# A change to a kernel

A Trainium2 kernel in Tile. Each change is traced through the code before it is run; then its result is given, and at the end why.

## The inputs

From the reference program:

~~~python
D_MODEL = 2048
BATCH = 1
SEQ = 256
DEPTH = 1
CHUNK = 64
N_MEM = 256
LN_EPS = 1e-5
ALPHA = (2 * DEPTH) ** 0.25
BETA = (8 * DEPTH) ** -0.25
D_LRU = D_MODEL
LRU_HEADS = 16
LRU_HEAD_DIM = D_LRU // LRU_HEADS
CONV_WIDTH = 4
LRU_C = 8.0
D_RWKV = D_MODEL
RWKV_HEAD_DIM = 64
RWKV_HEADS = D_RWKV // RWKV_HEAD_DIM
D_DECAY_LORA = 96
D_AAA_LORA = 96
D_GATE_LORA = 256
GN_EPS = 64e-5
D_RWKV_IN = 3 * D_RWKV + D_DECAY_LORA + D_AAA_LORA + D_GATE_LORA
N_IN = 2 * D_LRU + D_RWKV_IN + 2 * D_MODEL
XATTN_HEADS = 4
XATTN_HEAD_DIM = D_MODEL // XATTN_HEADS
D_FF = -(-(8 * D_MODEL) // (3 * 256)) * 256
kernel_name = 'hybrid_rglru_rwkv7_deepnorm_encoder'
_first_inputs = setup_inputs
~~~

The reference program's inputs, by name, type and shape:

~~~text
x: float32 [1, 256, 2048]
mem: float32 [1, 256, 2048]
ln_in_g: float32 [2048]
ln_in_b: float32 [2048]
w_in: float32 [1, 2048, 14784]
conv_w: float32 [1, 4, 2048]
conv_b: float32 [1, 2048]
lru_wa: float32 [1, 16, 128, 128]
lru_ba: float32 [1, 16, 128]
lru_wx: float32 [1, 16, 128, 128]
lru_bx: float32 [1, 16, 128]
lru_lambda: float32 [1, 2048]
rw_mu: float32 [1, 6592]
rw_w0: float32 [1, 2048]
rw_wB: float32 [1, 96, 2048]
rw_a0: float32 [1, 2048]
rw_aB: float32 [1, 96, 2048]
rw_gB: float32 [1, 256, 2048]
rw_kk: float32 [1, 2048]
rw_ka: float32 [1, 2048]
rw_rk: float32 [1, 32, 64]
rw_gn_g: float32 [1, 2048]
rw_gn_b: float32 [1, 2048]
w_out: float32 [1, 2048, 2048]
ln1_g: float32 [1, 2048]
ln1_b: float32 [1, 2048]
xa_wq: float32 [1, 2048, 2048]
xa_wk: float32 [1, 2048, 2048]
xa_wv: float32 [1, 2048, 2048]
xa_wo: float32 [1, 2048, 2048]
ln2_g: float32 [1, 2048]
ln2_b: float32 [1, 2048]
ffn_wg: float32 [1, 2048, 5632]
ffn_wu: float32 [1, 2048, 5632]
ffn_wd: float32 [1, 5632, 2048]
ln3_g: float32 [1, 2048]
ln3_b: float32 [1, 2048]
~~~

## The kernel

This version passes the check below.

~~~python
import math
from contextlib import ExitStack, contextmanager
from functools import partial
import numpy as np
import concourse.bass as bass
import concourse.tile as tile
from concourse import mybir
from concourse._compat import with_exitstack
F32 = mybir.dt.float32
F32R = mybir.dt.float32r
AF = mybir.ActivationFunctionType
ALU = mybir.AluOpType
AX = mybir.AxisListType
PSUM = bass.MemoryType.PSUM
P = 128
T = 256
D = 2048
NK = D // P
DFF = 5632
NF = DFF // P
NMEM = 256
XH = 4
XD = D // XH
NT = 16
NG = 4
DR = (7, 10)
PACE = (20, 28, 28, 16)
NB0, NB1 = 3, 5
XP, CP = 4, 5
ALPHA = float(2.0 ** 0.25)
LN_EPS = 1e-5
GN_EPS = 64e-5
CDEC = math.exp(-0.5)
_VEC = ["conv0", "conv1", "conv2", "conv3", "conv_b", "ba", "bx", "lam", "mu_r", "mu_k", "mu_v",
        "k_k", "k_a", "r_k", "gn_g", "gn_b", "g0", "b0", "g1", "b1", "g2", "b2"]
VO = {n: 16 * i for i, n in enumerate(_VEC)}
VO["mu_l"] = 16 * len(_VEC)
NV = VO["mu_l"] + 4
@with_exitstack
def trunk(ctx, tc, x, memT, vec, rows, consts, lruw, loraw, w_in, w_out, wq, wk, wv, wo, wgu, wd, out,
          dbg=None):
    nc = tc.nc
    dbg = dbg or {}
    def dump(name, t):
        if name in dbg:
            nc.gpsimd.dma_start(dbg[name], t)
    tc.cur_priority = 1000000
    units = [0]
    @contextmanager
    def stream(late=0):
        keep = tc.cur_priority
        tc.cur_priority = 64 * units[0] + late
        try:
            yield
        finally:
            tc.cur_priority = keep
    @contextmanager
    def ahead():
        keep = tc.cur_priority
        tc.cur_priority = 0
        try:
            yield
        finally:
            tc.cur_priority = keep
    waiting = []
    def defer(n, fn):
        waiting.append([n, fn])
    def passed(ins):
        for w in waiting:
            w[0] -= 1
        due = [w for w in waiting if w[0] <= 0]
        waiting[:] = [w for w in waiting if w[0] > 0]
        for w in due:
            with tc.issue_after(ins):
                w[1]()
    def flush():
        while waiting:
            waiting.pop(0)[1]()
    base = ctx.enter_context(tc.tile_pool(name="base", bufs=1))
    raws = ctx.enter_context(tc.tile_pool(name="raws", bufs=4))
    splits = ctx.enter_context(tc.tile_pool(name="splits", bufs=3))
    accs = [None]
    joins = [None]
    joins[0] = ctx.enter_context(tc.tile_pool(name="joins", bufs=2))
    dram = ctx.enter_context(tc.tile_pool(name="dram", bufs=1, space=bass.MemoryType.DRAM))
    vt = base.tile([P, NV], F32, name="vt")
    ct = base.tile([P, 768], F32, name="ct")
    ident = ct[:, 0:128]
    ones_blk = ct[:, 128:256]
    cmask = ct[:, 256:512]
    gmask = ct[:, 512:768].rearrange("p (o n) -> p o n", o=1)
    smask = ones_blk
    def col(name, i):
        return vt[:, VO[name] + i: VO[name] + i + 1]
    nlam = base.tile([P, 16], F32, name="nlam")
    epsl = base.tile([P, 2], F32, name="epsl")
    nc.vector.memset(epsl[:, 0:1], LN_EPS)
    nc.vector.memset(epsl[:, 1:2], GN_EPS)
    omu = base.tile([P, 52], F32, name="omu")
    oka = base.tile([P, 16], F32, name="oka")
    sp8 = base.tile([P, 16], F32, name="sp8")
    nsp8 = base.tile([P, 16], F32, name="nsp8")
    def softplus_consts(sp):
        lam = vt[:, VO["lam"]:VO["lam"] + 16]
        e = sp.tile([P, 16], F32, name="sp_e")
        z = sp.tile([P, 16], F32, name="sp_z")
        z2 = sp.tile([P, 16], F32, name="sp_z2")
        acc = sp.tile([P, 16], F32, name="sp_acc")
        nc.vector.tensor_scalar(nlam, lam, -1.0, None, ALU.mult)
        nc.vector.tensor_tensor(e, lam, nlam, ALU.max)
        nc.scalar.activation(e, e, AF.Exp, scale=-1.0)
        nc.vector.tensor_scalar(z, e, 2.0, None, ALU.add)
        nc.vector.reciprocal(z2, z)
        nc.vector.tensor_tensor(z, e, z2, ALU.mult)
        nc.vector.tensor_tensor(z2, z, z, ALU.mult)
        nc.vector.tensor_scalar(acc, z2, 1.0 / 19.0, 1.0 / 17.0, ALU.mult, ALU.add)
        for n in (15, 13, 11, 9, 7, 5, 3, 1):
            nc.vector.tensor_tensor(acc, acc, z2, ALU.mult)
            nc.vector.tensor_scalar(acc, acc, 1.0 / n, None, ALU.add)
        nc.vector.tensor_tensor(acc, acc, z, ALU.mult)
        nc.vector.tensor_scalar(acc, acc, 16.0, None, ALU.mult)
        nc.vector.tensor_scalar(z, nlam, 0.0, 8.0, ALU.max, ALU.mult)
        nc.vector.tensor_tensor(sp8, acc, z, ALU.add)
        nc.vector.tensor_scalar(nsp8, sp8, -1.0, None, ALU.mult)
    def split_half(src, hf):
        units[0] += 1
        with stream():
            raw = raws.tile([P, 1024], F32, name="raw")
            nc.sync.dma_start(raw, src[:, hf * 1024:(hf + 1) * 1024])
        with stream(16):
            h = splits.tile([P, 1024], F32R, name="wh")
            nc.scalar.copy(h, raw)
            l = splits.tile([P, 1024], F32R, name="wl")
            nc.vector.tensor_tensor(l, raw, h.bitcast(F32), ALU.subtract)
        return h, l
    both, keep = {}, []
    def wstat(src, xh, xl, acc):
        for hf in range(2):
            h, l = split_half(src, hf)
            for kk in range(8):
                k = hf * 8 + kk
                w = h[:, kk * P:(kk + 1) * P]
                nc.tensor.matmul(acc, w, both[id(xh[k])], start=(k == 0), stop=False)
            for kk in range(8):
                k = hf * 8 + kk
                mm = nc.tensor.matmul(acc[:, 0:T], l[:, kk * P:(kk + 1) * P], xh[k], start=False,
                                      stop=(k == 15))
            passed(mm.ins)
    def new_acc():
        return accs[0].tile([P, 512], F32, name="acc")
    def wtile(src, xh, xl, out=None):
        a = new_acc()
        wstat(src, xh, xl, a)
        with stream(32):
            t = joins[0].tile([P, T], F32, name="jl")
            nc.scalar.copy(t, a[:, T:2 * T])
            if out is None:
                out = joins[0].tile([P, T], F32, name="js")
            nc.vector.tensor_tensor(out, a[:, 0:T], t, ALU.add)
        return out
    def xstat(srcs, xh, xl):
        pt = [new_acc(), new_acc()]
        n = len(srcs)
        for u, src in enumerate(srcs):
            for hf in range(2):
                h, l = split_half(src, hf)
                first = u == 0 and hf == 0
                last = u == n - 1 and hf == 1
                for tt in range(2):
                    ts = slice(tt * P, (tt + 1) * P)
                    for kk in range(2):
                        k = u * 4 + hf * 2 + kk
                        w = h[:, kk * 512:(kk + 1) * 512]
                        nc.tensor.matmul(pt[tt], xh[k][:, ts], w, start=(first and kk == 0), stop=False)
                        nc.tensor.matmul(pt[tt], xl[k][:, ts], w, start=False, stop=False)
                    for kk in range(2):
                        k = u * 4 + hf * 2 + kk
                        nc.tensor.matmul(pt[tt], xh[k][:, ts], l[:, kk * 512:(kk + 1) * 512],
                                         start=False, stop=(last and kk == 1))
        return pt
    def split_to(src, h, l):
        nc.scalar.copy(h, src)
        nc.vector.tensor_tensor(l, src, h.bitcast(F32), ALU.subtract)
    def pair(pool, name, tag):
        t = pool.tile([P, 2 * T], F32R, name=name, tag=tag)
        h = t[:, 0:T]
        both[id(h)] = t
        keep.append(h)
        return h, t[:, T:2 * T]
    def pair_tiles(pool, n, tag):
        ps = [pair(pool, f"{tag}{k}", f"{tag}{k}") for k in range(n)]
        return [h for h, _ in ps], [l for _, l in ps]
    def ln_stats(st, pre, tt, nb):
        nc.vector.bn_stats(st[:, tt, nb, :], pre[:, tt, nb * 512:(nb + 1) * 512])
    def ln_rstd(small, st, tt):
        mv = small.tile([P, 2], F32, name="mv", tag=f"mv{tt}")
        nc.vector.bn_aggr(mv, st[:, tt])
        rs = small.tile([P, 1], F32, name="rs", tag=f"rs{tt}")
        nc.scalar.activation(rs, mv[:, 1:2], AF.Sqrt, bias=epsl[:, 0:1])
        nc.vector.reciprocal(rs, rs)
        nm = small.tile([P, 1], F32, name="nm", tag=f"nm{tt}")
        nc.vector.tensor_scalar(nm, mv[:, 0:1], rs, -1.0, ALU.mult, ALU.mult)
        return mv, rs, nm
    def load_sqrt(small):
        w = small.tile([P, 1], F32, name="warm")
        return nc.scalar.activation(w, epsl[:, 0:1], AF.Sqrt)
    def layer_norm(pre, st, gname, bname, psum, xh, xl, small, tags):
        mom = [ln_rstd(small, st, tt) for tt in range(2)]
        for nb in range(4):
            for tt in range(2):
                mv, rs, nm = mom[tt]
                s = pre[:, tt, nb * 512:(nb + 1) * 512]
                if tt == 0:
                    nc.vector.tensor_scalar(s, s, mv[:, 0:1], rs, ALU.subtract, ALU.mult)
                else:
                    nc.scalar.activation(s, s, AF.Identity, scale=rs, bias=nm)
            for k in range(4 * nb, 4 * nb + 4):
                pt = psum.tile([P, 512], F32, name="lnt", tag="mix")
                for tt in range(2):
                    nc.tensor.transpose(pt[:, tt * P:(tt + 1) * P], pre[:, tt, k * P:(k + 1) * P], ident)
                full = small.tile([P, T], F32, name="lnfull", tag=tags[k % len(tags)])
                if k % 4 == 1:
                    nc.scalar.activation(full, pt[:, 0:T], AF.Identity, scale=col(gname, k), bias=col(bname, k))
                else:
                    nc.vector.tensor_scalar(full, pt[:, 0:T], col(gname, k), col(bname, k), ALU.mult, ALU.add)
                nc.scalar.copy(xh[k], full)
                eng = nc.gpsimd if k % 4 == 3 else nc.vector
                eng.tensor_tensor(xl[k], full, xh[k].bitcast(F32), ALU.subtract)
    def affine_rows(pre, gi, name):
        with tc.tile_pool(name=name, bufs=2) as pool:
            for nb in range(8):
                s = slice(nb * 256, (nb + 1) * 256)
                gb = pool.tile([P, 2, 256], F32, name="gb")
                for n in range(2):
                    nc.scalar.dma_start(gb[:, n, :], rows[gi + n:gi + n + 1, s].broadcast_to([P, 256]))
                for tt in range(2):
                    nc.vector.tensor_tensor(pre[:, tt, s], pre[:, tt, s], gb[:, 0, :], ALU.mult)
                    nc.vector.tensor_tensor(pre[:, tt, s], pre[:, tt, s], gb[:, 1, :], ALU.add)
    h0_d = dram.tile([P, 2, 2048], F32, name="h0_d")
    xTh, xTl = pair_tiles(base, NK, "xT")
    ya_d = [dram.tile([P, T], F32, name=f"ya_d{k}") for k in range(NT)]
    k_d = [dram.tile([P, T], F32, name=f"k_d{k}") for k in range(NB1)]
    y_d = [dram.tile([P, T], F32, name=f"y_d{k}") for k in range(NT)]
    at = ExitStack()
    with ExitStack() as mx:
        rp = mx.enter_context(tc.tile_pool(name="recps", bufs=3, space=PSUM))
        mp = mx.enter_context(tc.tile_pool(name="mixps", bufs=3, space=PSUM))
        accs[0] = mx.enter_context(tc.tile_pool(name="accs", bufs=2, space=PSUM))
        wk1 = mx.enter_context(tc.tile_pool(name="wk1", bufs=1, side="right"))
        bx = ExitStack()
        boot = bx.enter_context(tc.tile_pool(name="boot", bufs=1))
        def mps():
            return mp.tile([P, 512], F32, name="mix", tag="mix")
        def rps():
            return rp.tile([P, 512], F32, name="rec", tag="rec")
        xt = boot.tile([P, 2, 2048], F32, name="xt")
        st = wk1.tile([P, 2, 4, 6], F32, name="st")
        with ahead():
            mraw = []
            for hf in range(2):
                tc.cur_priority = 65 + hf
                m = boot.tile([P, 8, T], F32, name=f"mraw{hf}")
                for q in range(2):
                    nc.sync.dma_start(m[:, 4 * q:4 * q + 4], memT[:, 8 * hf + 4 * q:8 * hf + 4 * q + 4, :])
                mraw.append(m)
        tc.cur_priority = 64 * XP + 1
        for tt in range(2):
            for hf in range(2):
                cs = slice(hf * 1024, (hf + 1) * 1024)
                nc.sync.dma_start(xt[:, tt, cs], x[tt * P:(tt + 1) * P, cs])
        tc.cur_priority = 64 * CP + 2
        nc.sync.dma_start(vt, vec)
        nc.sync.dma_start(ct, consts)
        tc.cur_priority = 1001000
        mTh, mTl = pair_tiles(boot, NK, "m")
        for k in range(NK):
            src = mraw[k // 8][:, k % 8, :]
            nc.scalar.copy(mTh[k], src)
            eng = nc.gpsimd if k % 4 == 3 else nc.vector
            eng.tensor_tensor(mTl[k], src, mTh[k].bitcast(F32), ALU.subtract)
        def early_key(k):
            kr = boot.tile([P, T], F32, name="kr", bufs=2)
            wtile(wk[k], mTh, mTl, out=kr)
            nc.sync.dma_start(k_d[k], kr)
        for k in range(NB0):
            early_key(k)
        for tt in range(2):
            for nb in range(4):
                ln_stats(st, xt, tt, nb)
        layer_norm(xt, st, "g0", "b0", mp, xTh, xTl, wk1, ("A", "B", "kkn", "kf"))
        for nb in range(4):
            s = slice(nb * 512, (nb + 1) * 512)
            nc.scalar.dma_start(h0_d[:, :, s], xt[:, :, s])
        for k in range(NB0, NB1):
            early_key(k)
        nc.vector.tensor_scalar(omu[:, 0:48], vt[:, VO["mu_r"]:VO["mu_r"] + 48], -1.0, 1.0, ALU.mult, ALU.add)
        nc.vector.tensor_scalar(omu[:, 48:52], vt[:, VO["mu_l"]:VO["mu_l"] + 4], -1.0, 1.0, ALU.mult, ALU.add)
        nc.vector.tensor_scalar(oka, vt[:, VO["k_a"]:VO["k_a"] + 16], -1.0, 1.0, ALU.mult, ALU.add)
        softplus_consts(wk1)
        bx.close()
        gx = ExitStack()
        grp = gx.enter_context(tc.tile_pool(name="grp", bufs=1, reuse_waits="tile"))
        rhsz = [grp.tile([P, 512], F32, name=f"rhsz{j}") for j in range(2)]
        for b in rhsz:
            nc.gpsimd.memset(b, 0.0)
        x1z = grp.tile([P, 2, 16, 32], F32, name="x1z")
        nc.gpsimd.memset(x1z, 0.0)
        zz = grp.tile([P, 2, 16, 32], F32, name="zz")
        nc.gpsimd.memset(zz, 0.0)
        ymat = grp.tile([P, 16, 64], F32, name="ymat")
        nc.gpsimd.memset(ymat, 0.0)
        dtg = grp.tile([P, 4, 4, 65], F32, name="dtg")
        nc.gpsimd.memset(dtg[:, :, :, 0:1], 1.0)
        def shifted(acc, mu_c, omu_c, out_t):
            with stream(32):
                nc.scalar.activation(out_t, acc, AF.Copy, scale=omu_c)
                nc.vector.scalar_tensor_tensor(out_t[:, 1:T], acc[:, 0:T - 1], mu_c, out_t[:, 1:T],
                                               ALU.mult, ALU.add)
        lo = [grp.tile([P, T], F32, name=f"lo{j}") for j in range(4)]
        for j in range(4):
            a = wtile(w_in[j], xTh, xTl)
            shifted(a, vt[:, VO["mu_l"] + j:VO["mu_l"] + j + 1], omu[:, 48 + j:49 + j], lo[j])
            if j == 0:
                nc.scalar.activation(lo[j], lo[j], AF.Tanh)
            if j < 2:
                nc.gpsimd.memset(lo[j][96:97, :], 1.0)
            else:
                nc.scalar.activation(lo[j], lo[j], AF.Sigmoid)
        def decay_rates(g, jp, rates):
            if jp == 0:
                rates.append(grp.tile([P, 4, T], F32, name="avg"))
                rates.append(grp.tile([P, 4, T], F32, name="evg"))
            avg, evg = rates
            lw = wk1.tile([P, 2, 2, P], F32, name="lw")
            nc.gpsimd.dma_start(lw, loraw[2 * g + jp, :, 0:2])
            for n, dst in ((0, evg), (1, avg)):
                ps = mps()
                for jj in range(2):
                    nc.tensor.matmul(ps[:, jj * T:(jj + 1) * T], lw[:, n, jj, :], lo[n], start=True, stop=True)
                nc.scalar.activation(dst[:, 2 * jp:2 * jp + 2], ps.rearrange("p (j t) -> p j t", j=2), AF.Sigmoid)
            for j in range(2 * jp, 2 * jp + 2):
                nc.vector.tensor_tensor_scan(evg[:, j], cmask, evg[:, j], 0.0, ALU.mult, ALU.add)
        def decay_exps(avg, evg):
            dm = grp.tile([P, 4, 4], F32, name="dm", bufs=2)
            ev4 = evg.rearrange("p j (c t) -> p j c t", c=4)
            for j in range(4):
                nc.scalar.activation(dtg[:, j, :, 1:65], ev4[:, j], AF.Exp, scale=-CDEC)
            nc.vector.tensor_copy(dm, dtg[:, :, :, 64])
            nc.scalar.activation(evg, evg, AF.Exp, scale=CDEC)
            return avg, evg, dm
        def rwkv_group(g, pace, avg, evg, dm):
            kkr = grp.tile([P, 4, 4, P], F32, name="kkr")
            gt = grp.tile([P, 4, 2, 4, P], F32, name="gt")
            bkt = grp.tile([P, 4, 4, P], F32, name="bkt")
            sv = grp.tile([P, 4, 512], F32, name="sv")
            yb = wk1.tile([P, 4, T], F32, name="yb", bufs=2)
            scr = dram.tile([2, 2, 16, 32, 32], F32, name="scr", bufs=2)
            scx = dram.tile([2, 2, 16, 16, 2, 32], F32, name="scx", bufs=2)
            nc.gpsimd.memset(sv[64:128, 0::2, :], 0.0)
            nc.gpsimd.memset(sv[0:64, 1::2, :], 0.0)
            for j in range(4):
                i = 4 * g + j
                u = 4 + 3 * i
                fs = slice(j * P, (j + 1) * P)
                tile_stage(g, j, i, u, fs, avg[:, j], evg[:, j], dtg[:, j], kkr[:, j], bkt, sv, yb, gt)
            def chain():
                recurrence(g, kkr, gt, bkt, sv, dm, yb, scr, scx, pace)
            defer(3, chain)
            return yb
        def halves(tl):
            b = tl.rearrange("p c n -> p (c n)").rearrange("p (a n) -> p a n", a=2)
            return b[:, :, 0:64], b[:, :, 192:256], b[:, :, 64:192]
        def parity(tl):
            v = tl.rearrange("p (c t) -> p c t", c=4)
            return v[:, 0::2], v[:, 1::2]
        def tile_stage(g, j, i, u, fs, av, ev, dt, kr, bkt, sv, yb, gt):
            z = {}
            q = {}
            def key_direction():
                zk = z["k"]
                sq = wk1.tile([P, T], F32, name="sq", tag="A")
                nc.scalar.activation(sq, zk, AF.Square, scale=col("k_k", i))
                ps = mps()
                nc.tensor.matmul(ps[:, 0:T], ones_blk, sq, start=True, stop=True)
                nrm = wk1.tile([P, T], F32, name="nrm", tag="B")
                nc.scalar.activation(nrm, ps[:, 0:T], AF.Sqrt)
                nc.vector.tensor_scalar(nrm, nrm, 1e-12, None, ALU.max)
                nc.vector.reciprocal(nrm, nrm)
                kkn = wk1.tile([P, T], F32, name="kkn")
                nc.vector.scalar_tensor_tensor(kkn, zk, col("k_k", i), nrm, ALU.mult, ALU.mult)
                nc.vector.tensor_tensor(halves(kr)[2].rearrange("p a (b t) -> p a b t", b=2),
                                        kkn.rearrange("p (a b t) -> p a b t", a=2, b=2),
                                        dt[:, :, 0:64].rearrange("p (a b) t -> p a b t", a=2), ALU.mult)
                bk = wk1.tile([P, 4, P], F32, name="bk", bufs=2)
                ae = wk1.tile([P, T], F32, name="ae", tag="B")
                nc.vector.tensor_tensor(ae, av, ev, ALU.mult)
                ba, bb, bc = halves(bk)
                nc.vector.tensor_tensor(bc, kkn.rearrange("p (a n) -> p a n", a=2),
                                        ae.rearrange("p (a n) -> p a n", a=2), ALU.mult)
                kf = wk1.tile([P, T], F32, name="kf")
                nc.vector.tensor_scalar(kf, av, col("k_a", i), oka[:, i:i + 1], ALU.mult, ALU.add)
                nc.vector.tensor_tensor(kf, kf, zk, ALU.mult)
                k0, k1 = parity(kf)
                e0, e1 = parity(ev)
                nc.vector.tensor_tensor(ba, k0, e0, ALU.mult)
                nc.vector.tensor_tensor(bb, k1, e1, ALU.mult)
                q["bk"], q["kf"] = bk, kf
            def receptance():
                ra, rb, _ = halves(kr)
                r0, r1 = parity(z["r"])
                nc.vector.tensor_tensor(ra, r0, dt[:, 0::2, 1:65], ALU.mult)
                nc.vector.tensor_tensor(rb, r1, dt[:, 1::2, 1:65], ALU.mult)
                q["rkf"] = wk1.tile([P, T], F32, name="rkf", tag="A")
                nc.vector.scalar_tensor_tensor(q["rkf"], z["r"], col("r_k", i), q["kf"], ALU.mult, ALU.mult)
            def values():
                ps = mps()
                for a in range(2):
                    nc.tensor.transpose(ps[:, a * P:(a + 1) * P], z["v"][:, a * P:(a + 1) * P], ident)
                psv = ps[:, 0:T].rearrange("p (a n) -> p a n", a=2)
                nc.scalar.copy(sv[0:64, 0::2, fs], psv[0:64])
                nc.scalar.copy(sv[64:128, 1::2, fs], psv[64:128])
                ps = mps()
                nc.tensor.matmul(ps[:, 0:T], ones_blk, q["rkf"], start=True, stop=True)
                nc.vector.tensor_tensor(yb[:, j, :], ps[:, 0:T], z["v"], ALU.mult)
            def key_rows():
                ps = mps()
                for c in range(4):
                    nc.tensor.transpose(ps[:, c * P:(c + 1) * P], q["bk"][:, c, :], ident)
                nc.scalar.copy(bkt[:, j], ps.rearrange("p (c n) -> p c n", c=4))
            def products():
                pt = [mps(), mps()]
                for c in range(4):
                    for hh in range(2):
                        rows = slice(64 * hh, 64 * hh + 64)
                        nc.tensor.matmul(pt[hh][:, c * P:(c + 1) * P], q["bk"][rows, c, :], kr[rows, c, :],
                                         start=True, stop=True)
                for hh in range(2):
                    ps = pt[hh]
                    nc.vector.tensor_tensor(gt[:, j, hh].rearrange("p (a b) n -> p a (b n)", a=2),
                                            ps.rearrange("p (a n) -> p a n", a=2),
                                            gmask.broadcast_to([P, 2, 256]), ALU.mult)
            for nm, n in (("k", 1), ("r", 0), ("v", 2)):
                a = wtile(w_in[u + n], xTh, xTl)
                z[nm] = wk1.tile([P, T], F32, name=f"z{nm}", bufs=2)
                shifted(a, col("mu_" + nm, i), omu[:, 16 * n + i:16 * n + i + 1], z[nm])
                if nm == "k":
                    defer(2, key_direction)
                elif nm == "r":
                    defer(1, receptance)
            defer(1, values)
            defer(2, key_rows)
            defer(3 if j == 3 else 4, products)
        def recurrence(g, kkr, gt, bkt, sv, dm, yb, scr, scx, pace):
            gi = gt.rearrange("p i h c n -> p (i h) c n")
            for pr in range(2):
                q = 64 * (1 - pr)
                for b in range(2):
                    r0 = q + 32 * b
                    with ahead():
                      nc.sync.dma_start(
                        scr[b, pr].rearrange("(i a) s t -> s i a t", a=2),
                        gi[r0:r0 + 32, :, pr::2, r0:r0 + 32])
            al = grp.tile([P, 32, 32], F32, name="al", tag="t4")
            for jh in range(2):
                with ahead():
                  nc.sync.dma_start(al[64 * jh:64 * jh + 64],
                                    scr.rearrange("b p i s t -> (b p i) s t"))
            xi = grp.tile([P, 16, 32], F32, name="xi", tag="t2a")
            pd = grp.tile([P, 16, 32], F32, name="pd", tag="t2b")
            nc.vector.memset(al.rearrange("p s t -> p (s t)")[:, 0:1024:33], -1.0)
            nc.vector.memset(xi, 0.0)
            xf = xi.rearrange("p j t -> p (j t)")
            nc.vector.memset(xf[0:64, 0:512:34], 1.0)
            nc.vector.memset(xf[64:128, 1:512:34], 1.0)
            for t in range(1, 32):
                nj = t // 2 + 1
                nc.vector.tensor_tensor(pd[:, 0:nj, 0:t + 1], xi[:, 0:nj, 0:t + 1],
                                        al[:, 0:t + 1, t].rearrange("p (o s) -> p o s", o=1)
                                        .broadcast_to([P, nj, t + 1]), ALU.mult)
                nc.vector.tensor_reduce(xi[:, 0:nj, t], pd[:, 0:nj, 0:t + 1], AX.X, ALU.add, negate=True)
            with ahead():
                for jh in range(2):
                    nc.sync.dma_start(scx[:, :, :, :, jh, :].rearrange("b p i j t -> (b p i) j t"),
                                      xi[64 * jh:64 * jh + 64])
                for b in range(2):
                    for pr in range(2):
                        r0 = 64 * (1 - pr) + 32 * b
                        nc.sync.dma_start(ymat[r0:r0 + 32, :, 32 * b:32 * b + 32],
                                          scx[b, pr].rearrange("i j h t -> (j h) i t"))
            defer(pace, partial(chunk_steps, g, kkr, gt, bkt, sv, dm, yb, gi))
        def chunk_steps(g, kkr, gt, bkt, sv, dm, yb, gi):
            for pr in range(2):
                q = 64 * (1 - pr)
                nc.vector.transpose(x1z[q:q + 32, pr], ymat[q:q + 32, :, 0:32])
            psz = rps()
            for pr in range(2):
                q = 64 * (1 - pr)
                for it in range(16):
                    lhsT = gi[:, it // 2, (it % 2) * 2 + pr, q + 32:q + 64]
                    nc.tensor.matmul(psz[q + 32:q + 64, it * 32:(it + 1) * 32], lhsT, x1z[:, pr, it, :],
                                     start=True, stop=True, skip_group_check=True)
            for pr in range(2):
                q = 64 * (1 - pr)
                nc.scalar.copy(zz[q + 32:q + 64, pr].rearrange("p i t -> p (i t)"), psz[q + 32:q + 64, :])
            psy = rps()
            for pr in range(2):
                q = 64 * (1 - pr)
                for it in range(16):
                    nc.tensor.matmul(psy[q:q + 32, it * 32:(it + 1) * 32], zz[:, pr, it, :], ymat[:, it, 32:64],
                                     start=True, stop=True, skip_group_check=True)
            for pr in range(2):
                q = 64 * (1 - pr)
                nc.vector.tensor_scalar(ymat[q:q + 32, :, 32:64],
                                        psy[q:q + 32, :].rearrange("p (i t) -> p i t", i=16), -1.0, None, ALU.mult)
            dump(f"ymat{g}", ymat)
            smat = grp.tile([P, 512], F32, name="smat", tag="t2a")
            ott = grp.tile([P, 2, 512], F32, name="ott", tag="t4")
            ot = [ott[:, a] for a in range(2)]
            for c in range(4):
                pp = c % 2
                p0, q0 = 64 * pp, 64 * (1 - pp)
                pso = rps()
                first = True
                if c > 0:
                    for j in range(4):
                        nc.tensor.matmul(pso[:, j * P:(j + 1) * P], kkr[:, j, c, :], smat[:, j * P:(j + 1) * P],
                                         start=first, stop=False, skip_group_check=True)
                        first = False
                for h in range(8):
                    hs = slice(h * 64, (h + 1) * 64)
                    nc.tensor.matmul(pso[q0:q0 + 64, hs], gi[:, h, c, q0:q0 + 64], sv[:, c, hs],
                                     start=(c == 0 and h == 0), stop=False, skip_group_check=True)
                rz = rhsz[pp]
                nc.scalar.copy(rz[q0:q0 + 64, :], pso[q0:q0 + 64, :])
                pss = rps()
                for h in range(8):
                    hs = slice(h * 64, (h + 1) * 64)
                    nc.tensor.matmul(pss[q0:q0 + 64, hs], ymat[:, h * 2 + c // 2, :], rz[:, hs],
                                     start=True, stop=True, skip_group_check=True)
                nc.vector.tensor_scalar(sv[q0:q0 + 64, c, :], pss[q0:q0 + 64, :], -1.0, None, ALU.mult)
                if c < 3:
                    dms = grp.tile([P, 512], F32, name="dms")
                    for j in range(4):
                        nc.gpsimd.tensor_scalar(dms[:, j * P:(j + 1) * P], smask, dm[:, j, c:c + 1], None, ALU.mult)
                    psn = rps()
                    for j in range(4):
                        nc.tensor.matmul(psn[:, j * P:(j + 1) * P], bkt[:, j, c, :], sv[:, c, j * P:(j + 1) * P],
                                         start=True, stop=True, skip_group_check=True)
                    if c == 0:
                        nc.vector.tensor_tensor(smat, psn, dms, ALU.mult)
                    else:
                        nc.vector.tensor_tensor(smat, psn, smat, ALU.add)
                        nc.vector.tensor_tensor(smat, smat, dms, ALU.mult)
                for h in range(8):
                    hs = slice(h * 64, (h + 1) * 64)
                    nc.tensor.matmul(pso[p0:p0 + 64, hs], gi[:, h, c, p0:p0 + 64], sv[:, c, hs],
                                     start=(c == 0 and h == 0), stop=(h == 7), skip_group_check=True)
                nc.scalar.copy(ot[c // 2][p0:p0 + 64, :], pso[p0:p0 + 64, :])
            for a in range(2):
                o3 = ot[a].rearrange("p (h v) -> p h v", h=8)
                sm = wk1.tile([P, 8], F32, name="gsm")
                nc.vector.tensor_reduce(sm, o3, AX.X, ALU.add)
                nc.vector.tensor_scalar(sm, sm, 1.0 / 64.0, None, ALU.mult)
                nc.vector.tensor_tensor(o3, o3, sm.rearrange("p (h o) -> p h o", o=1).broadcast_to([P, 8, 64]),
                                        ALU.subtract)
                sqo = grp.tile([P, 512], F32, name="sqo", tag="t2b")
                nc.scalar.activation(sqo, ot[a], AF.Square)
                vr = wk1.tile([P, 8], F32, name="gvr")
                nc.vector.tensor_reduce(vr, sqo.rearrange("p (h v) -> p h v", h=8), AX.X, ALU.add)
                nc.scalar.activation(vr, vr, AF.Sqrt, scale=1.0 / 64.0, bias=epsl[:, 1:2])
                rv = wk1.tile([P, 8], F32, name="grv")
                nc.vector.reciprocal(rv, vr)
                nc.vector.tensor_tensor(o3, o3, rv.rearrange("p (h o) -> p h o", o=1).broadcast_to([P, 8, 64]),
                                        ALU.mult)
            for j in range(4):
                i = 4 * g + j
                fs = slice(j * P, (j + 1) * P)
                lw = wk1.tile([P, 2, P], F32, name="lwg", bufs=2)
                nc.gpsimd.dma_start(lw, loraw[i // 2, :, 2:4, i % 2])
                ps = rps()
                for a in range(2):
                    last = nc.tensor.transpose(ps[:, a * P:(a + 1) * P], ot[a][:, fs], ident)
                on = wk1.tile([P, T], F32, name="on", tag="A")
                nc.scalar.activation(on, ps[:, 0:T], AF.Identity, scale=col("gn_g", i), bias=col("gn_b", i))
                nc.vector.tensor_tensor(on, on, yb[:, j, :], ALU.add)
                ps = rps()
                with tc.issue_after(last.ins):
                    for a in range(2):
                        nc.tensor.matmul(ps[:, 0:T], lw[:, a, :], lo[2 + a], start=(a == 0), stop=(a == 1))
                nc.vector.tensor_tensor(yb[:, j, :], on, ps[:, 0:T], ALU.mult)
            dump(f"yb{g}", yb)
        evac = [None]
        def lru_pair(i0, late=None):
            st = []
            def recurrent_gates(i, uc, lrw):
                ps = mps()
                for n in range(2):
                    nc.tensor.matmul(ps[:, n * T:(n + 1) * T], lrw[:, n, :], uc, start=True, stop=True)
                rr = wk1.tile([P, T], F32, name="rr", bufs=2)
                nc.scalar.activation(rr, ps[:, 0:T], AF.Sigmoid, bias=col("ba", i))
                ii = wk1.tile([P, T], F32, name="ii", bufs=2)
                nc.scalar.activation(ii, ps[:, T:2 * T], AF.Sigmoid, bias=col("bx", i))
                nc.vector.tensor_tensor(ii, ii, uc, ALU.mult)
                th = wk1.tile([P, T], F32, name="th", bufs=2)
                nc.scalar.activation(th, rr, AF.Tanh, scale=sp8[:, i:i + 1])
                st.append((i, rr, ii, th))
            for i in (i0, i0 + 1):
                lrw = wk1.tile([P, 2, P], F32, name="lrw", bufs=2)
                nc.gpsimd.dma_start(lrw, lruw[:, i])
                ua = wk1.tile([P, T], F32, name="ur", tag="ge", bufs=2)
                wtile(w_in[52 + 3 * i], xTh, xTl, out=ua)
                uc = wk1.tile([P, T], F32, name="uc", bufs=2)
                with stream(32):
                    evac[0] = nc.scalar.activation(uc, ua, AF.Identity, scale=col("conv3", i),
                                                   bias=col("conv_b", i))
                    for s in (1, 2, 3):
                        nc.vector.scalar_tensor_tensor(uc[:, s:T], ua[:, 0:T - s], col(f"conv{3 - s}", i),
                                                       uc[:, s:T], ALU.mult, ALU.add)
                defer(4, partial(recurrent_gates, i, uc, lrw))
            gates = []
            for i in (i0, i0 + 1):
                ga = wtile(w_in[53 + 3 * i], xTh, xTl)
                ge = wk1.tile([P, T], F32, name="ge", bufs=2)
                with stream(32):
                    nc.scalar.activation(ge, ga, AF.Square, scale=math.sqrt(0.044715))
                    nc.vector.scalar_tensor_tensor(ge, ge, 1.0, ga, ALU.add, ALU.mult)
                    nc.scalar.activation(ge, ge, AF.Sigmoid, scale=2.0 * math.sqrt(2.0 / math.pi))
                    nc.vector.tensor_tensor(ge, ge, ga, ALU.mult)
                gg = wtile(w_in[54 + 3 * i], xTh, xTl)
                sa = wk1.tile([P, T], F32, name="sa", bufs=2)
                with stream(32):
                    last = nc.scalar.activation(sa, gg, AF.Sigmoid)
                nc.vector.tensor_tensor(sa, sa, ge, ALU.mult)
                gates.append(sa)
            with tc.issue_after(last.ins):
                for i, rr, ii, th in st:
                    nc.scalar.activation(rr, rr, AF.Exp, scale=nsp8[:, i:i + 1])
                if late is not None:
                    late()
            for i, rr, ii, th in st:
                a2 = wk1.tile([P, T], F32, name="a2", tag="sb", bufs=2)
                nc.scalar.activation(a2, rr, AF.Square)
                nc.vector.scalar_tensor_tensor(th, a2, 1.0, th, ALU.add, ALU.mult)
            def scans():
                with tc.issue_after(evac[0].ins):
                    for i, rr, ii, th in st:
                        nc.scalar.activation(th, th, AF.Sqrt)
                for (i, rr, ii, th), sa in zip(st, gates):
                    nc.vector.tensor_tensor(ii, ii, th, ALU.mult)
                    nc.vector.tensor_tensor_scan(th, rr, ii, 0.0, ALU.mult, ALU.add)
                    nc.vector.tensor_tensor(sa, th, sa, ALU.mult)
                    nc.sync.dma_start(ya_d[i], sa)
                    dump(f"ya{i}", sa)
            defer(5, scans)
        def gate_group(g, yb):
            for j in range(4):
                i = 4 * g + j
                gb = wtile(w_in[100 + i], xTh, xTl)
                sb = wk1.tile([P, T], F32, name="sb", bufs=2)
                with stream(32):
                    nc.scalar.activation(sb, gb, AF.Sigmoid)
                nc.vector.tensor_tensor(sb, sb, yb[:, j, :], ALU.mult)
                yr = wk1.tile([P, T], F32, name="yar", bufs=2)
                with ahead():
                    nc.gpsimd.dma_start(yr, ya_d[i])
                nc.vector.tensor_tensor(yr, sb, yr, ALU.add)
                if g < NG - 1:
                    with ahead():
                        nc.sync.dma_start(y_d[i], yr)
                else:
                    split_to(yr, yh[i], yl[i])
                dump(f"y{i}", yr)
        prev = None
        rates = []
        for jp in range(2):
            decay_rates(0, jp, rates)
        for g in range(NG):
            yb = rwkv_group(g, PACE[g], *(rates if g else decay_exps(*rates)))
            if prev is not None:
                gate_group(g - 1, prev)
            if g < NG - 1:
                rates, full = [], []
                defer(DR[0], partial(decay_rates, g + 1, 0, rates))
                defer(DR[1], partial(decay_rates, g + 1, 1, rates))
                lru_pair(4 * g)
                lru_pair(4 * g + 2, late=lambda: full.append(decay_exps(*rates)))
                rates = full[0]
            prev = yb
        lru_pair(NT - 4)
        gx.close()
        mid = ctx.enter_context(tc.tile_pool(name="mid", bufs=1, reuse_waits="tile"))
        hres = mid.tile([P, 2, 2048], F32, name="hres")
        ap1 = at.enter_context(tc.tile_pool(name="attn1", bufs=1, reuse_waits="tile"))
        yh, yl = pair_tiles(ap1, NK, "A")
        yload = []
        for k in range(NT - 4):
            yr = ap1.tile([P, T], F32, name="yr", tag=f"B{k}")
            nc.gpsimd.dma_start(yr, y_d[k])
            yload.append(yr)
        lru_pair(NT - 2)
        flush()
        for k in range(NT - 4):
            split_to(yload[k], yh[k], yl[k])
        gate_group(NG - 1, prev)
    mp = ctx.enter_context(tc.tile_pool(name="mps2", bufs=4, reuse_waits="tile", space=PSUM))
    accs[0] = ctx.enter_context(tc.tile_pool(name="accs2", bufs=4, reuse_waits="tile", space=PSUM))
    def residual(nb, pt, st):
        for tt in range(2):
            s = hres[:, tt, nb * 512:(nb + 1) * 512]
            nc.vector.scalar_tensor_tensor(s, s, ALPHA, pt[tt], ALU.mult, ALU.add)
            ln_stats(st, hres, tt, nb)
    with at:
        ap_ = at.enter_context(tc.tile_pool(name="attn", bufs=1, reuse_waits="tile"))
        sm_ = at.enter_context(tc.tile_pool(name="attns", bufs=1, reuse_waits="tile"))
        for nb in range(4):
            s = slice(nb * 512, (nb + 1) * 512)
            nc.gpsimd.dma_start(hres[:, :, s], h0_d[:, :, s])
        affine_rows(hres, 0, "gb0")
        dump("h0", hres)
        st = ap_.tile([P, 2, 4, 6], F32, name="st1")
        for nb in range(4):
            pt = xstat([w_out[nb, u] for u in range(4)], yh, yl)
            residual(nb, pt, st)
        dump("pre1", hres)
        layer_norm(hres, st, "g1", "b1", mp, xTh, xTl, sm_, ("f0", "f1", "f2"))
        mTh, mTl = pair_tiles(ap1, NK, "B")
        for k in range(2):
            mraw = ap_.tile([P, 8, T], F32, name="mraw", tag=f"vh{k}")
            nc.scalar.dma_start(mraw, memT[:, 8 * k:8 * k + 8, :])
            for kk in range(8):
                split_to(mraw[:, kk, :], mTh[8 * k + kk], mTl[8 * k + kk])
        kTh, kTl = pair_tiles(ap1, NK, "A")
        for k in range(NB1):
            kr = ap1.tile([P, T], F32, name="kr", tag=f"Kr{k % 2}")
            nc.scalar.dma_start(kr, k_d[k])
            split_to(kr, kTh[k], kTl[k])
        for k in range(NB1, NK):
            a = wtile(wk[k], mTh, mTl)
            split_to(a, kTh[k], kTl[k])
        vh = [ap_.tile([P, 2048], F32R, name=f"vh{m}", tag=f"vh{m}") for m in range(2)]
        vl = [ap_.tile([P, 2048], F32R, name=f"vl{m}") for m in range(2)]
        for nb in range(4):
            pt = xstat([wv[nb, u] for u in range(4)], mTh, mTl)
            for m in range(2):
                split_to(pt[m], vh[m][:, nb * 512:(nb + 1) * 512], vl[m][:, nb * 512:(nb + 1) * 512])
        oTh, oTl = [None] * NK, [None] * NK
        sc = float(XD) ** -0.5
        for hd in range(XH):
            b0 = 4 * (hd % 2)
            qs = [pair(ap1, "q", f"B{b0 + k}") for k in range(4)]
            qh, ql = [h for h, _ in qs], [l for _, l in qs]
            for k in range(4):
                a = wtile(wq[hd * 4 + k], xTh, xTl)
                split_to(a, qh[k], ql[k])
            pp = [pair(ap1, "pT", f"B{8 + b0 // 2 + m}") for m in range(2)]
            pTh, pTl = [h for h, _ in pp], [l for _, l in pp]
            pn = []
            for tt in range(2):
                ts = slice(tt * P, (tt + 1) * P)
                ps = mp.tile([P, 512], F32, name="mix", tag="mix")
                s = ps[:, 0:NMEM]
                for k in range(4):
                    kk = hd * 4 + k
                    nc.tensor.matmul(s, qh[k][:, ts], kTh[kk], start=(k == 0), stop=False)
                    nc.tensor.matmul(s, qh[k][:, ts], kTl[kk], start=False, stop=False)
                    nc.tensor.matmul(s, ql[k][:, ts], kTh[kk], start=False, stop=(k == 3))
                mxx = sm_.tile([P, 1], F32, name="mxx")
                nc.vector.tensor_reduce(mxx, s, AX.X, ALU.max)
                pe = ap1.tile([P, NMEM], F32, name="pe", tag=f"B{12 + b0 // 2 + tt}")
                nc.vector.tensor_scalar(pe, s, mxx, None, ALU.subtract)
                sme = sm_.tile([P, 1], F32, name="sme")
                last = nc.scalar.activation(pe, pe, AF.Exp, scale=sc, accum_out=sme)
                rse = sm_.tile([P, 1], F32, name="rse")
                nc.vector.reciprocal(rse, sme)
                nc.vector.tensor_scalar(pe, pe, rse, None, ALU.mult)
                pn.append(pe)
            for m in range(2):
                ps = mp.tile([P, 512], F32, name="mix", tag="mix")
                for tt in range(2):
                    nc.tensor.transpose(ps[:, tt * P:(tt + 1) * P], pn[tt][:, m * P:(m + 1) * P], ident)
                split_to(ps[:, 0:T], pTh[m], pTl[m])
            for k in range(4):
                kk = hd * 4 + k
                cs = slice(kk * P, (kk + 1) * P)
                ps = mp.tile([P, 512], F32, name="mix", tag="mix")
                o = ps[:, 0:T]
                for m in range(2):
                    nc.tensor.matmul(o, vh[m][:, cs], pTh[m], start=(m == 0), stop=False)
                    nc.tensor.matmul(o, vh[m][:, cs], pTl[m], start=False, stop=False)
                    nc.tensor.matmul(o, vl[m][:, cs], pTh[m], start=False, stop=(m == 1))
                oTh[kk], oTl[kk] = pair(ap1, "oT", f"A{kk}")
                split_to(o, oTh[kk], oTl[kk])
            if hd == 0:
                affine_rows(hres, 2, "gb1")
        dump("h1", hres)
        with tc.issue_after(last.ins):
            load_sqrt(sm_)
        st = ap_.tile([P, 2, 4, 6], F32, name="st2")
        for nb in range(4):
            pt = xstat([wo[nb, u] for u in range(4)], oTh, oTl)
            residual(nb, pt, st)
        dump("pre2", hres)
        layer_norm(hres, st, "g2", "b2", mp, xTh, xTl, sm_, ("f0", "f1", "f2"))
    with ExitStack() as fx:
        fp = fx.enter_context(tc.tile_pool(name="ffn", bufs=1, reuse_waits="tile"))
        fs_ = fx.enter_context(tc.tile_pool(name="ffs", bufs=2, reuse_waits="tile"))
        fh, fl = pair_tiles(fp, NF, "f")
        for f in range(NF):
            ag = wtile(wgu[2 * f], xTh, xTl)
            sg = fs_.tile([P, T], F32, name="fsg")
            last = nc.scalar.activation(sg, ag, AF.Silu)
            au = wtile(wgu[2 * f + 1], xTh, xTl)
            nc.vector.tensor_tensor(sg, sg, au, ALU.mult)
            split_to(sg, fh[f], fl[f])
            if f == 1:
                affine_rows(hres, 4, "gb2")
                dump("h2", hres)
        with tc.issue_after(last.ins):
            load_sqrt(fs_)
        gb = fp.tile([P, 2, 2048], F32, name="gb3")
        for n in range(2):
            nc.scalar.dma_start(gb[:, n, :], rows[6 + n:7 + n, :].broadcast_to([P, 2048]))
        st = fs_.tile([P, 2, 4, 6], F32, name="st3")
        for nb in range(4):
            pt = xstat([wd[nb, u] for u in range(11)], fh, fl)
            residual(nb, pt, st)
        mom = [ln_rstd(fs_, st, tt) for tt in range(2)]
        for tt, nb in ((0, 0), (0, 3), (1, 3), (0, 1), (1, 0), (0, 2), (1, 1), (1, 2)):
            mv, rs, nm = mom[tt]
            s = slice(nb * 512, (nb + 1) * 512)
            hs = hres[:, tt, s]
            if nb == 3:
                nc.scalar.activation(hs, hs, AF.Identity, scale=rs, bias=nm)
                nc.gpsimd.tensor_tensor(hs, hs, gb[:, 0, s], ALU.mult)
                nc.gpsimd.tensor_tensor(hs, hs, gb[:, 1, s], ALU.add)
            else:
                nc.vector.scalar_tensor_tensor(hs, hs, mv[:, 0:1], gb[:, 0, s], ALU.subtract, ALU.mult)
                nc.vector.scalar_tensor_tensor(hs, hs, rs, gb[:, 1, s], ALU.mult, ALU.add)
            nc.sync.dma_start(out[tt * P:(tt + 1) * P, s], hs)
def _pack_w(w):
    k, n = w.shape
    return np.ascontiguousarray(w.reshape(k // P, P, n // P, P).transpose(2, 1, 0, 3)).reshape(n // P, P, k)
def _pack_x(w):
    k, n = w.shape
    return np.ascontiguousarray(
        w.reshape(k // 512, 4, P, n // 512, 512).transpose(3, 0, 2, 1, 4)).reshape(n // 512, k // 512, P, 2048)
def _consts():
    c = np.zeros((P, 768), np.float32)
    c[:, 0:128] = np.eye(P)
    hb = np.arange(P) // 64
    blk = (hb[:, None] == hb[None, :]).astype(np.float32)
    c[:, 128:256] = blk
    m = np.ones(T, np.float32)
    m[::64] = 0.0
    c[:, 256:512] = m[None, :]
    s = np.arange(64)
    strict = (s[:, None] < s[None, :]).astype(np.float32)
    incl = (s[:, None] <= s[None, :]).astype(np.float32)
    even = np.concatenate([np.tile(incl, (2, 1)), np.tile(strict, (2, 1))], axis=1)
    odd = np.concatenate([np.tile(strict, (2, 1)), np.tile(incl, (2, 1))], axis=1)
    c[:, 512:768] = np.concatenate([even, odd], axis=1)
    return c
def _layout(i):
    a = {k: np.asarray(v) for k, v in i.items()}
    o = {}
    o["x"] = a["x"][0]
    o["memT"] = np.ascontiguousarray(a["mem"][0].T.reshape(NK, P, T).transpose(1, 0, 2))
    mu = a["rw_mu"][0]
    def pad(v, n):
        return np.concatenate([v, np.zeros(n - v.shape[0], v.dtype)])
    v = {"conv0": a["conv_w"][0, 0], "conv1": a["conv_w"][0, 1], "conv2": a["conv_w"][0, 2],
         "conv3": a["conv_w"][0, 3], "conv_b": a["conv_b"][0], "ba": a["lru_ba"][0], "bx": a["lru_bx"][0],
         "lam": a["lru_lambda"][0], "mu_r": mu[0:2048], "mu_k": mu[2048:4096], "mu_v": mu[4096:6144],
         "k_k": a["rw_kk"][0], "k_a": a["rw_ka"][0],
         "r_k": a["rw_rk"][0], "gn_g": a["rw_gn_g"][0], "gn_b": a["rw_gn_b"][0],
         "g0": a["ln_in_g"], "b0": a["ln_in_b"], "g1": a["ln1_g"][0], "b1": a["ln1_b"][0],
         "g2": a["ln2_g"][0], "b2": a["ln2_b"][0]}
    cols = [v[n].reshape(16, P).T for n in _VEC]
    ml = np.concatenate([pad(mu[6144:6240], P), pad(mu[6240:6336], P), mu[6336:6592]])
    cols.append(ml.reshape(4, P).T)
    o["vec"] = np.ascontiguousarray(np.concatenate(cols, axis=1))
    o["rows"] = np.stack([a["ln_in_g"], a["ln_in_b"], a["ln1_g"][0], a["ln1_b"][0],
                          a["ln2_g"][0], a["ln2_b"][0], a["ln3_g"][0], a["ln3_b"][0]])
    o["consts"] = _consts()
    o["lruw"] = np.ascontiguousarray(
        np.stack([a["lru_wa"][0], a["lru_wx"][0]], axis=1).transpose(2, 0, 1, 3))
    wB = np.concatenate([a["rw_wB"][0], a["rw_w0"], np.zeros((31, D), np.float32)])
    aB = np.concatenate([a["rw_aB"][0], a["rw_a0"], np.zeros((31, D), np.float32)])
    gB = a["rw_gB"][0]
    lw = np.stack([wB, aB, gB[0:P], gB[P:2 * P]], axis=1)
    o["loraw"] = np.ascontiguousarray(lw.reshape(P, 4, NT // 2, 2, P).transpose(2, 0, 1, 3, 4))
    w = a["w_in"][0]
    b = 4096
    zc = np.zeros((D, 32), np.float32)
    parts = [w[:, b + 6144:b + 6240], zc, w[:, b + 6240:b + 6336], zc, w[:, b + 6336:b + 6592]]
    for t in range(NT):
        for s in (b, b + 2048, b + 4096):
            parts.append(w[:, s + t * P:s + (t + 1) * P])
    ga = b + 6592
    for t in range(NT):
        for s in (0, 2048, ga):
            parts.append(w[:, s + t * P:s + (t + 1) * P])
    parts.append(w[:, ga + 2048:ga + 4096])
    o["w_in"] = _pack_w(np.concatenate(parts, axis=1))
    o["w_out"] = _pack_x(a["w_out"][0])
    o["wq"] = _pack_w(a["xa_wq"][0])
    o["wk"] = _pack_w(a["xa_wk"][0])
    o["wv"] = _pack_x(a["xa_wv"][0])
    o["wo"] = _pack_x(a["xa_wo"][0])
    gu = np.stack([a["ffn_wg"][0].reshape(D, NF, P), a["ffn_wu"][0].reshape(D, NF, P)], axis=2)
    o["wgu"] = _pack_w(gu.reshape(D, 2 * DFF))
    o["wd"] = _pack_x(a["ffn_wd"][0])
    return o
_NAMES = ["x", "memT", "vec", "rows", "consts", "lruw", "loraw", "w_in", "w_out", "wq", "wk", "wv", "wo",
          "wgu", "wd"]
def kernel(**inputs):
    import concourse.bacc as bacc
    from concourse.bass_utils import run_bass_kernel_spmd
    o = _layout(inputs)
    nc = bacc.Bacc("TRN2", target_bir_lowering=False, num_devices=1)
    arrays, args = {}, []
    for n in _NAMES:
        a = np.ascontiguousarray(o[n])
        arrays[f"in_{n}_dram"] = a
        args.append(nc.dram_tensor(f"in_{n}_dram", a.shape, mybir.dt.from_np(a.dtype), kind="ExternalInput").ap())
    args.append(nc.dram_tensor("out_0_dram", (T, D), F32, kind="ExternalOutput").ap())
    with tile.TileContext(nc) as tc:
        trunk(tc, *args)
    r = run_bass_kernel_spmd(nc, [arrays], core_ids=[0])
    return r.results[0]["out_0_dram"].reshape(1, T, D)
~~~

## The check

Each version is built for the chip and then run in the instruction-level simulator with its race detector on. The run must end, and the outputs must be finite and agree with the reference within bounds. A version can fail by a data race, a semaphore race, a deadlock, NaN or inf, wrong values, a read of memory that it has not written, or a refusal by the build. The simulator fills memory that was never written with NaN and refuses most reads of bytes that still belong to an earlier tile. Tile gives a tile its slot at its first write; tiles of one tag take their slots in the order in which the code first writes them, while other ready work may be reordered; a deadlock over slots is found when the kernel is built.

## Change 1, to the kernel above

~~~diff
--- before.py
+++ after.py
@@ -24,7 +24,7 @@
 NT = 16
 NG = 4
 DR = (7, 10)
-PACE = (20, 28, 28, 16)
+PACE = (20, 28, 20, 20)
 NB0, NB1 = 3, 5
 XP, CP = 4, 5
 ALPHA = float(2.0 ** 0.25)
@@ -226,6 +226,11 @@
                 nc.scalar.copy(xh[k], full)
                 eng = nc.gpsimd if k % 4 == 3 else nc.vector
                 eng.tensor_tensor(xl[k], full, xh[k].bitcast(F32), ALU.subtract)
+    def affine_block(pre, g, b, nb):
+        s = slice(nb * 512, (nb + 1) * 512)
+        for tt in range(2):
+            nc.vector.tensor_tensor(pre[:, tt, s], pre[:, tt, s], g[:, s], ALU.mult)
+            nc.vector.tensor_tensor(pre[:, tt, s], pre[:, tt, s], b[:, s], ALU.add)
     def affine_rows(pre, gi, name):
         with tc.tile_pool(name=name, bufs=2) as pool:
             for nb in range(8):
@@ -682,10 +687,15 @@
                 rates, full = [], []
                 defer(DR[0], partial(decay_rates, g + 1, 0, rates))
                 defer(DR[1], partial(decay_rates, g + 1, 1, rates))
-                lru_pair(4 * g)
-                lru_pair(4 * g + 2, late=lambda: full.append(decay_exps(*rates)))
+                exps = lambda: full.append(decay_exps(*rates))
+                if g < NG - 2:
+                    lru_pair(4 * g)
+                    lru_pair(4 * g + 2, late=exps)
+                else:
+                    lru_pair(4 * g, late=exps)
                 rates = full[0]
             prev = yb
+        lru_pair(NT - 6)
         lru_pair(NT - 4)
         gx.close()
         mid = ctx.enter_context(tc.tile_pool(name="mid", bufs=1, reuse_waits="tile"))
@@ -715,11 +725,15 @@
         for nb in range(4):
             s = slice(nb * 512, (nb + 1) * 512)
             nc.gpsimd.dma_start(hres[:, :, s], h0_d[:, :, s])
-        affine_rows(hres, 0, "gb0")
-        dump("h0", hres)
+        gb0 = []
+        for n in range(2):
+            b = ap_.tile([P, 2048], F32, name="gb0", tag=f"vh{n}")
+            nc.gpsimd.dma_start(b, rows[n:n + 1, :].broadcast_to([P, 2048]))
+            gb0.append(b)
         st = ap_.tile([P, 2, 4, 6], F32, name="st1")
         for nb in range(4):
             pt = xstat([w_out[nb, u] for u in range(4)], yh, yl)
+            affine_block(hres, gb0[0], gb0[1], nb)
             residual(nb, pt, st)
         dump("pre1", hres)
         layer_norm(hres, st, "g1", "b1", mp, xTh, xTl, sm_, ("f0", "f1", "f2"))
~~~

### Trace

1. The hunks, in order.
   - `PACE` goes from `(20, 28, 28, 16)` to `(20, 28, 20, 20)`. It sets the pass on which `chunk_steps` of groups 2 and 3 is emitted, which touches `sv`, `kkr`, `gt`, `dm` and the PSUM tag `rec`.
   - A new `affine_block(pre, g, b, nb)` does four VectorE ops per 512-column block of `hres`.
   - Group 2 now runs only `lru_pair(4 * g, late=exps)`. `lru_pair(NT - 6)` moves behind the group loop. This touches `ya_d`, the `wk1` tags, `rates`, `dm` and `dtg`.
   - `affine_rows(hres, 0, "gb0")` and its dump go. Two `[P, 2048]` tiles with tags `vh0` and `vh1` come in, and `affine_block` is called before each `residual`.

2. The pass counter. `wstat` calls `passed` once per half, so one `wtile` is 2 passes, `rwkv_group` (12 wtiles) is 24, `gate_group` is 8 and `lru_pair` (6 wtiles) is 12. Counting from the first group:
   - g=0: rwkv 0 to 24, chain at 27, chunk(0) at 47, pairs to 48.
   - g=1: rwkv 48 to 72, gate(0) to 80, chain at 75, chunk(1) at 103, pairs to 104.
   - g=2: rwkv 104 to 128, chain at 131, chunk(2) at 131+20 = 151, gate(1) 128 to 136, `lru_pair(8)` 136 to 148.
   - g=3: rwkv 148 to 172, chain at 175, chunk(3) at 195, gate(2) 172 to 180. After the loop, `lru_pair(10)` runs 180 to 192 and `lru_pair(12)` 192 to 204.

3. Does `late=exps` come too early for `rates`? `DR = (7, 10)` is registered at 136, so the two `decay_rates` calls run at 143 and 146. `late` runs at the end of the wtiles, at 148. Both halves of `avg` and `evg` exist, `rates` has two entries, and `rates = full[0]` finds its element. The lambda is called in the iteration that made it, so it sees the right `rates` and `full`. The `dm` tag has `bufs=2`: dm(3) takes the slot of dm(1), whose last reader was chunk(1) at 103. This closes.

4. Can chunk(2) at 151 collide with group 3, which starts at 148? `nc.gpsimd.memset(sv[64:128, 0::2, :], 0.0)` for the new `sv` is emitted at 148, and `sv` has one slot in `grp`. The old `sv` is still read and written by chunk(2) at 151. The new `sv` gets its slot at that memset, so the memset must wait for the release of the old one. Could this be a cycle? chunk(2) is placed behind a matmul of the `r` projection of tile 12 (pass 151), which needs only weights, `xT` and an `acc` slot. None of those needs the new `sv`. The other single-slot tiles follow: `kkr` of group 3 is first written by `key_direction`, deferred by 2 after pass 150, hence at 152, and `bkt` and `gt` come later still. No cycle appears in the printed lines; the memset is only delayed.

5. Does chunk(3) at 195 finish being emitted before `gx.close()`? The close follows `lru_pair(12)`, at 204, so the code emits it 9 passes earlier. That is in order.

6. Which pair writes which `ya_d`, and who reads it when? The write is in `scans`: `nc.sync.dma_start(ya_d[i], sa)` for `i` in `(i0, i0 + 1)`. The read is in `gate_group(g, yb)`: `nc.gpsimd.dma_start(yr, ya_d[i])` with `i = 4 * g + j`.
   - First trip, gate(0), at g=1, passes 72 to 80: reads `ya_d[0..3]`. Pairs 0 and 2 ended at 36 and 48, with scans 5 passes later, at 41 and 53. Written first.
   - Middle, gate(1), passes 128 to 136: reads `ya_d[4..7]`. Pairs 4 and 6 ended at 92 and 104, scans at 97 and 109. Written first.
   - gate(2), at g=3, passes 172 to 180: reads `ya_d[8..11]`. `lru_pair(8)` ended at 148, scans at 153, so `ya_d[8]` and `ya_d[9]` are written.

7. Who writes `ya_d[10]` and `ya_d[11]` before gate(2)? Only a pair with `i0 = 10` can. Before the change it was `lru_pair(4 * g + 2, ...)` at g=2. The new code skips that call, because `g < NG - 2` is `2 < 2`, which is false. Its replacement is `lru_pair(NT - 6)`, and 16 - 6 = 10, but that stands behind the loop. The loop's last iteration has already called `gate_group(g - 1, prev)` with g - 1 = 2. So the loads at j=2 and j=3 of gate(2), at about passes 178 and 180, name `ya_d[10]` and `ya_d[11]`, while `scans` for that pair is due at 192+5 = 197.

8. Could a dependency repair this order? Dependencies are tracked from the order in which accesses are traced. At the load no earlier write of `ya_d[10]` exists, so the later store becomes a write after a read, not a producer. The load also sits in `ahead()`, at priority 0, which favours its early issue. `ya_d` tiles are separate DRAM tiles, each written only by `scans`, so nothing else fills those bytes. The read is of memory never written, on every schedule. Its value would go through `tensor_tensor(yr, sb, yr, ALU.add)` to `y_d[10]` and then into `yload[10]`.

9. A correction to one reading of step 8: the load may be refused before a byte moves. Either way the fault is a read of a tile that nothing has written. How the builder words it is not in the printed lines.

10. The `gb0` tiles. `ap_.tile([P, 2048], F32, tag=f"vh{n}")` is 8 KiB per partition, as are `mraw` (8 × 256 × 4) and `vh`. The tag order is gb0, then `mraw` k=0,1, then `vh`. The last reader of `gb0` is `affine_block` at nb=3, which does not depend on the later tiles. The broadcast of `rows[n:n + 1, :]` gives gain row 0 and bias row 1, matching `rows`.

11. `affine_block` runs before `residual` on the same columns of `hres`. `hres` is loaded per `nb` by the gpsimd DMA, so each block is scaled and shifted once and then multiplied by `ALPHA`. Operands are fp32 in SBUF on VectorE with all starts at partition 0, so the Trainium skill's rule about two VectorE inputs starting in different quadrants is met. This part is sound.

12. Weighing. The delayed `sv` memset is a question of waiting only. The load of `ya_d[10]` and `ya_d[11]` ahead of their only writer is certain and does not depend on timing. NaN in the output would be a later consequence, and a build-time stop another face of the same read. The forecast is a failure by reading memory that was never written.

Verdict before the run: it reads memory that it has not written, or goes out of bounds (chance of passing: 3 in 100).

### Result

The version produced NaN or inf.

~~~text
NonfiniteError: ya_d10_106 has 32768 nan elements, 100%
~~~

## Trying a fix

Step 7 found it: `ya_d10_106` is the tile `ya_d[10]`, and its 32768 NaN elements are all of P × T = 128 × 256. The writer `lru_pair(NT - 6)` must be traced before `gate_group(2)` loads tiles 10 and 11; here it still stands after group 3's projections.

~~~diff
--- before.py
+++ after.py
@@ -683,4 +683,6 @@
             yb = rwkv_group(g, PACE[g], *(rates if g else decay_exps(*rates)))
             if prev is not None:
+                if g == NG - 1:
+                    lru_pair(NT - 6)
                 gate_group(g - 1, prev)
             if g < NG - 1:
@@ -696,5 +698,4 @@
                 rates = full[0]
             prev = yb
-        lru_pair(NT - 6)
         lru_pair(NT - 4)
         gx.close()
~~~

The pair now spans passes 172 to 184, and its `scans` runs at 189. `gate_group(2)` traces its loads of tiles 10 and 11 after passes 190 and 192, so both follow their stores, though the first by only one pass. `chunk_steps` of group 3 stays at 195, before `gx.close()` at 204. Left over are the delayed `sv` memset and the reuse of tags `vh0` and `vh1`; neither shows a cycle, so a pass is likely. Chance of passing: 88 in 100.

The patched version passed the check.

The pass confirms that `ya_d[10]` and `ya_d[11]` now have a producer traced before their loads; the `PACE` and `gb0` hunks passed only in company, and the patched version was not run on a chip. This is a cure, and group 2 still runs one pair. It gives up having `gate_group(2)` ahead of the moved pair. Moving that gate behind the loop, directly after `lru_pair(NT - 6)`, would trace the same order, but the `yb` of group 2 would have to be kept for it, since `prev` holds that of group 3 by then.

## Why change 1 failed

The rule is that Tile takes dependencies from the order in which accesses are traced, so a store traced after a load cannot feed it. Before the change `lru_pair(4 * g + 2, ...)` at g=2 kept these lines safe, one group ahead of the gate.

A chip would be harmed too (not run): by the code the load fetches whatever DRAM held, which enters `y_d` and then the output projection.

The trace in hindsight. Step 7 decided it, and recounting gives the same 178, 180 and 197.

The run reported NaN at the DRAM tile itself, as the fault of steps 7 and 8 requires. Step 9 allowed that the load "may be refused"; the build went through.

Step 4 held as far as the check goes: the patched version keeps the `sv` memset at 148 ahead of chunk(2) at 151 and passes, so no deadlock over that slot exists. The runs showed no second fault.

To carry over. When a producer call moves across a loop whose iterations consume an earlier iteration's results, list for each buffer index the trace position of its write and its first read. A store traced after the load becomes a write after a read and supplies nothing.
